# A change to a kernel

A Trainium2 kernel in raw Bass. Each change is traced through the code before it is run; then its result is given, and at the end why.

## The inputs

From the reference program:

~~~python
D_MODEL = 1024
BATCH = 1
SEQ = 256
DEPTH = 2
DEC_BATCH = 8
DEC_SEQ = 8
PAST_LEN = 2048
PAGE_SIZE = 128
D_RNN = D_MODEL
N_RNN_HEADS = 16
RNN_BLOCK = D_RNN // N_RNN_HEADS
RG_CONV_W = 4
RG_C = 8.0
D_CONV = D_MODEL
CC_CONV_W = 31
D_FF = 2816
N_EXPERTS = 8
TOP_K = 2
D_FF_EXPERT = 1408
N_DENSE = (DEPTH + 1) // 2
N_MOE = DEPTH // 2
D_IN = 2 * D_RNN + 2 * D_CONV + 2 * D_MODEL
EPS = 1e-6
kernel_name = "hybrid_rglru_conformer_adaln_moe_step"
_drawn_inputs = setup_inputs
def setup_inputs(seed: int = 0) -> dict:
    key = jax.random.key(seed)
    ks = iter(jax.random.split(key, 48))
    nrm = lambda shape, s: jax.random.normal(next(ks), shape, jnp.float32) * s
    D = D_MODEL
    u = jax.random.uniform(next(ks), (DEPTH, D_RNN), jnp.float32, 0.9, 0.999)
    a0 = u ** (1.0 / RG_C)
    rg_lambda = jnp.log(a0) - jnp.log1p(-a0)
    return {
        "x_prompt": nrm((BATCH, SEQ, D), 1.0),
        "x_sample": nrm((DEC_BATCH, DEC_SEQ, D), 1.0),
        "c_prompt": nrm((BATCH, D), 1.0),
        "c_sample": nrm((DEC_BATCH, D), 1.0),
        "state_rglru_h": nrm((DEPTH, DEC_BATCH, D_RNN), 0.5),
        "state_rglru_conv": nrm((DEPTH, DEC_BATCH, RG_CONV_W - 1, D_RNN), 1.0),
        "state_cconv": nrm((DEPTH, DEC_BATCH, CC_CONV_W - 1, D_CONV), 0.5),
        "ada_w": nrm((DEPTH, D, 6 * D), 0.5 * D ** -0.5),
        "ada_b": nrm((DEPTH, 6 * D), 0.02),
        "norm1_g": 1.0 + nrm((DEPTH, D), 0.02),
        "norm2_g": 1.0 + nrm((DEPTH, D), 0.02),
        "w_in": nrm((DEPTH, D, D_IN), D ** -0.5),
        "rg_conv_w": nrm((DEPTH, RG_CONV_W, D_RNN), RG_CONV_W ** -0.5),
        "rg_conv_b": nrm((DEPTH, D_RNN), 0.02),
        "rg_wa": nrm((DEPTH, N_RNN_HEADS, RNN_BLOCK, RNN_BLOCK), RNN_BLOCK ** -0.5),
        "rg_ba": nrm((DEPTH, D_RNN), 0.02),
        "rg_wx": nrm((DEPTH, N_RNN_HEADS, RNN_BLOCK, RNN_BLOCK), RNN_BLOCK ** -0.5),
        "rg_bx": nrm((DEPTH, D_RNN), 0.02),
        "rg_lambda": rg_lambda,
        "w_branch_a": nrm((DEPTH, D_RNN, D), D_RNN ** -0.5),
        "cc_dw_w": nrm((DEPTH, CC_CONV_W, D_CONV), CC_CONV_W ** -0.5),
        "cc_dw_b": nrm((DEPTH, D_CONV), 0.02),
        "cc_ln_g": 1.0 + nrm((DEPTH, D_CONV), 0.02),
        "cc_ln_b": nrm((DEPTH, D_CONV), 0.02),
        "w_branch_b": nrm((DEPTH, D_CONV, D), D_CONV ** -0.5),
        "b_branch_b": nrm((DEPTH, D), 0.02),
        "w_out": nrm((DEPTH, D, D), D ** -0.5),
        "ffn_w_gate": nrm((N_DENSE, D, D_FF), D ** -0.5),
        "ffn_w_up": nrm((N_DENSE, D, D_FF), D ** -0.5),
        "ffn_w_down": nrm((N_DENSE, D_FF, D), D_FF ** -0.5),
        "moe_router_w": nrm((N_MOE, D, N_EXPERTS), D ** -0.5),
        "moe_router_b": nrm((N_MOE, N_EXPERTS), 0.01),
        "moe_w_gate": nrm((N_MOE, N_EXPERTS, D, D_FF_EXPERT), D ** -0.5),
        "moe_w_up": nrm((N_MOE, N_EXPERTS, D, D_FF_EXPERT), D ** -0.5),
        "moe_w_down": nrm((N_MOE, N_EXPERTS, D_FF_EXPERT, D), D_FF_EXPERT ** -0.5),
        "final_norm_g": 1.0 + nrm((D,), 0.02),
    }
def setup_inputs(seed=0):
    import zlib
    import numpy as np
    out = dict(_drawn_inputs(seed))
    spreads = {}
    factors = {'rg_ba': 8.0, 'rg_bx': 3.862, 'final_norm_g': 2.953}
    for name, (base, spread) in spreads.items():
        noise = np.random.default_rng([zlib.crc32(name.encode()), seed]).standard_normal(out[name].shape)
        drawn = base * np.exp(spread * noise) if base else spread * noise
        out[name] = __import__('jax').numpy.asarray(drawn.astype(out[name].dtype))
    for name, factor in factors.items():
        out[name] = (out[name] * factor).astype(out[name].dtype)
    return out
~~~

## The kernel

This version passes the check below. Parts that the changes do not touch are left out, as marked.

~~~python
from contextlib import ExitStack
from functools import partial
import concourse.bass as bass
from concourse import mybir
F32 = mybir.dt.float32
F32R = mybir.dt.float32r
BF16 = mybir.dt.bfloat16
I32 = mybir.dt.int32
ALU = mybir.AluOpType
ACT = mybir.ActivationFunctionType
AX = mybir.AxisListType
P = 128
DEPTH = 2
D = 1024
NT = D // P
TP = 256
# ... lines 17 to 24 left out
NE = 8
FE = 1408
NFE = FE // P
# ... lines 28 to 46 left out
LOW_N = [sum(ON_POOL[k] == ON_POOL[c] and not PLAIN[k] for k in range(c + 1)) for c in range(NCHUNK)]
HI_N = [sum(not PLAIN[k] for k in range(c + 1)) for c in range(NCHUNK)]
ADA0_SLOT = (0, 1, 2, 3, 3, 0, 4, 0, 4, 0, 4, 4)
ADA0_AFTER = (0, 0, 0, 0, 4, 4, 5, 6, 7, 8, 9, 11)
ADA0_LANDED = tuple(16 * sum(ADA0_SLOT[u] == ADA0_SLOT[s] for u in range(s + 1)) for s in range(NSLICE))
ADA1_LANDED = tuple(16 * (sum(z == s % 2 for z in ADA0_SLOT) + s // 2 + 1) for s in range(NSLICE))
MCH = 8 * 352
MPER = 12
GW, DW = FE // 4, D // 4
# ... lines 56 to 62 stand in the diff
for _l in range(DEPTH):
    for _name, _w in (("n1g", NT), ("n2g", NT), ("rgw", KR * NT), ("rgb", NT), ("ba", NT), ("bx", NT),
                      ("lam", NT), ("ccw", KC * NT), ("ccb", NT), ("lng", NT), ("lnb", NT), ("bbb", NT),
                      ("adab", 48), ("h0", NT * NB)):
        _COL[_name, _l] = _n
        _n += _w
for _name, _w in (("fg", NT), ("c", NT * NSEQ), ("wr", NT * NE), ("br", NE)):
# ... lines 70 to 74 left out
for _name, _w in (("ident", P), ("tri", P), ("iota", P), ("sel", NSEQ), ("jlt", NE * NE), ("eidx", NE),
                  ("blk", NBLK)):
# ... lines 77 to 83 left out
def build(nc, stream, ada, moe, cols_d, cst_d, wrg_d, x_d, rc_d, cc_d, y_o, h_o, rc_o, cc_o):
    with ExitStack() as ctx:
# ... lines 86 to 88 left out
        def place(name, shape, dt, offset=None):
            size = 2 if dt == BF16 else 4
            for n in shape[1:]:
                size *= n
            if offset is None:
                offset = at[0]
                at[0] += (size + 31) // 32 * 32
            return nc.alloc_sbuf_tensor_at(name, shape, dt, offset=offset)
# ... lines 97 to 104 left out
        small = place("small", [P, 8, DEPTH, NT], F32)
        mod = [place(f"mod{l}", [P, 48, NSEQ], F32) for l in range(DEPTH)]
        assert at[0] - o_csil >= NG * DW * 4
# ... lines 108 to 115 left out
        nbi = place("nbi", [P, 2], I32)
        pick2 = place("pick2", [P, 2 * NSEQ], F32)
        ebi = place("ebi", [P, NBLK + NLAST], I32)
# ... lines 119 to 121 left out
        assert NSEQ * PC <= T
# ... lines 123 to 140 left out
        assert 2 * T * 4 <= 3072 and o_tmp + 3072 + NT * T * 4 <= o_ring
# ... lines 142 to 150 left out
        assert 2 * T * 4 + NT * NB * PC * 4 <= NT * T * 4
        prod = place("prod", [P, 2, NB // 2 * TS, KC], F32)
        assert at[0] <= 229344, at[0]
        h_hi = place("h_hi", [P, NF, T], F32R, o_arena)
        h_lo = place("h_lo", [P, NF, T], F32R, o_arena + NF * T * 4)
        assert o_arena + 2 * NF * T * 4 <= o_a
        NA = 4
        assert NA * 512 == 2 * D and o_arena + 49152 <= o_a
        adas = [[place(f"ada0_{i}", [P, NT, 512], F32, o) for i, o in enumerate(
# ... lines 160 to 164 left out
        o_e = o_arena + 2 * NT * FE * 4
        o_s = o_ring + 4 * NFE * DW * 4
        hn = place("hn", [P, NT, T], F32, o_xn)
        acc = place("acc", [P, NT, T], F32, o_xn)
        route = place("route", [P, 2560], F32, o_xn + 10240)
        gsil = place("gsil", [P, NG, GW], F32, o_xn + 10240)
        hT = place("hT", [P, NG, NFE, GS], F32, o_xn + 10240 + 4224)
        assert o_xn + 10240 + 2 * 4224 <= o_tmp
        hn_tok = place("hn_tok", [P, 3, D], F32, o_tmp)
        assert o_tmp + 3 * D * 4 <= o_ring
# ... lines 175 to 182 stand in the diff
        assert o_e + 5120 + 3840 + 704 <= 229344
        assert o_s + 3072 + 512 <= o_arena
        row = place("row", [P, 4, T], F32, o_e)
        wt = place("wt", [P, NG, T], F32, o_e + 5120)
        assert o_e + 5120 + 3840 <= 229344 and o_e >= o_v
        picked = place("picked", [P, NG, DW], F32, o_tmp)
        rows_d = nc.dram_tensor("token_rows", (T * 4, DW), F32, kind="Internal").ap()
        y = place("y", [P, NG, DW], F32, o_csil)
        ps = [ctx.enter_context(nc.psum_tensor(f"ps{i}", [P, 512], F32)) for i in range(8)]
        def col(name, l, i):
            n = _COL[name, l] if l is not None else _COL[name]
            return cols[:, bass.ds(n + i, 1)]
# ... lines 195 to 197 left out
        def ct(name, w):
            return cst[:, _CST[name]:_CST[name] + w]
        ident = ct("ident", P)
# ... lines 201 to 265 left out
        acc_zero = sem("acc_zero")
        m_done = sem("m_done")
# ... lines 268 to 270 left out
        rows_ready = sem("rows_ready")
        moe_step = sem("moe_step")
        rows_out = sem("rows_out")
        now_ready = sem("now_ready")
        now_seen = sem("now_seen")
        picked_landed = sem("picked_landed")
        xs_ready = sem("xs_ready")
        gsil_ready = sem("gsil_ready")
        hT_ready = sem("hT_ready")
        y_ready = sem("y_ready")
        wt_ready = sem("wt_ready")
        sc_done = sem("sc_done")
        acc_done = sem("acc_done")
# ... lines 284 to 298 left out
        def split_ready(e, c):
            if PLAIN[c]:
                e.wait_ge(chunk_done, c + 1)
            elif ON_POOL[c]:
# ... lines 303 to 315 left out
        def bank_free(e, c):
# ... lines 317 to 323 left out
            elif j < BB:
                e.wait_ge(evac_done, evac_n(p))
            elif j < WO:
                e.wait_ge(tm_made, NT * l + j - BB + 1)
            elif j < PER_LAYER:
                e.wait_ge(x_upd, 2 * NT * l + j - WO + 1)
            elif j % 2 == 0:
# ... lines 331 to 336 left out
        R_SEL, R_P, R_T, R_W, R_C, R_N, R_BASE = 0, 24, 48, 64, 88, 112, 144
# ... lines 338 to 340 left out
        R_S = 2440
        block = ctx.enter_context(nc.Block())
        @block.sync
        def _(e):
# ... lines 345 to 404 left out
            def fetch_gate(ex):
                for q in range(4):
                    e.dma_start(gbuf[:, q, :, :].rearrange("p k f -> p (k f)"), moe[ex * MPER + 2 * q]
                                ).then_inc(g_landed, 16)
            def fetch_up(ex):
                for q in range(4):
                    e.dma_start(ubuf[:, q, :, :].rearrange("p k f -> p (k f)"), moe[ex * MPER + 2 * q + 1]
                                ).then_inc(u_landed, 16)
            def fetch_down(ex):
                for q in range(4):
                    e.dma_start(dbuf[:, q, :, :].rearrange("p f d -> p (f d)"), moe[ex * MPER + 8 + q]
                                ).then_inc(d_landed, 16)
            e.wait_ge(out_done, DEPTH * STORES)
            e.wait_ge(m_ready, 2 * NT)
            fetch_gate(0)
            e.wait_ge(chunk_done, NCHUNK)
            fetch_down(0)
            e.wait_ge(stat_done, 8)
            fetch_up(0)
            for t, m in enumerate(TT):
                e.wait_ge(hn_part, 2 * t + 2)
# ... lines 426 to 450 stand in the diff
            e.wait_ge(out_done, DEPTH * STORES + 16 * NT)
        @block.gpsimd
        def _(e):
            e.memset(ones[:], 1.0).then_inc(const_ready, 1)
            e.memset(eps[:], EPS).then_inc(const_ready, 1)
            e.memset(csil[:], 0.0).then_inc(const_ready, 1)
            def low(a, b):
                for c in range(a, b):
# ... lines 459 to 462 left out
                    e.tensor_tensor(wlo[:, s, :], raw[:, s, :], whi[:, s, :].bitcast(F32), ALU.subtract
# ... lines 464 to 467 left out
            def product(l, h):
# ... lines 469 to 474 left out
                window = bass.AP(a.tensor, a.offset, [list(a.ap[0]), [PC + TS, NB // 2], [1, TS], [1, KC]])
# ... lines 476 to 502 left out
            e.wait_ge(norm_ready, NT)
            low(4, 9)
            mixer(0, 9)
            c1 = C_LAYER[1]
            e.wait_ge(chunk_done, c1)
            pads()
            e.wait_ge(norm_ready, 3 * NT)
# ... lines 510 to 517 stand in the diff
                e.wait_ge(now_ready, n + 1)
                e.sem_inc(now_seen, 1)
                for g in range(groups):
                    e.indirect_dma_start(out=picked[:, g, :], out_offset=None, in_=rows_d[:, :],
# ... lines 522 to 534 stand in the diff
                e.matmul(out, w[0], x2[0], start=start, stop=False)
                e.matmul(out, w[0], x2[1], start=False, stop=False)
                return e.matmul(out, w[1], x2[0], start=False, stop=stop)
            def wtile(s, u):
                return whi[:, s, u * P:(u + 1) * P], wlo[:, s, u * P:(u + 1) * P]
            def main(a, b, xs, ready=None):
                for c in range(a, b):
# ... lines 542 to 544 left out
                    for k in range(NT):
                        if ready is not None and c == a:
                            e.wait_ge(*ready(k))
# ... lines 548 to 563 left out
            def plain(a, b, buf, ready=None):
                for c in range(a, b):
# ... lines 566 to 568 left out
                    for k in range(NT):
                        if c == a and ready is not None:
                            e.wait_ge(*ready(k))
# ... lines 572 to 608 left out
            def spread_lanes(buf, done, bank):
                e.matmul(ps[bank][:, 0:T], ones[:], buf[:], start=True, stop=True).then_inc(done, 1)
# ... lines 611 to 614 left out
            e.sem_inc(ada_turned, 1)
# ... lines 616 to 623 left out
            for l in range(DEPTH):
# ... lines 625 to 679 left out
                if l == 0:
# ... lines 681 to 701 left out
                    for m in range(NT):
                        for k in range(NF - 4, NF):
# ... lines 704 to 709 left out
                            elif k == NF - 1:
# ... lines 711 to 713 left out
            for t, m in enumerate(TT):
                for k in range(NT):
                    n = _COL["wr"] + k * NE
                    mm = e.matmul(ps[0][0:m, t * NE:(t + 1) * NE], hn[:, k, t * P:t * P + m],
                                  cols[:, n:n + NE], start=k == 0, stop=k == NT - 1)
            mm.then_inc(r_pe, 1)
            for t, m in enumerate(TT):
# ... lines 721 to 726 left out
            for t in range(4):
                for u in range(3 if t == 0 else t):
                    w = ones[:] if t == 0 or u < t - 1 else ct("tri", P)
                    mm = e.matmul(ps[1][:, t * NE:(t + 1) * NE], w, sel[:, u * NE:(u + 1) * NE], start=u == 0,
# ... lines 731 to 733 left out
            for n in range(2):
                for t, m in enumerate(TT):
                    hit = R_HIT + (3 * n + t) * P
                    inn = R_IN + (3 * n + t) * NGRP
                    mm = e.matmul(ps[0][:, 0:NGRP], route[0:m, hit:hit + P], route[0:m, inn:inn + NGRP],
# ... lines 739 to 741 left out
            nbig = e.value_load(nbi[0:1, 0:1], min_val=NE - NLAST, max_val=NBLK)
            e.wait_ge(hn_part, 6)
            e.wait_ge(r_dve, 4)
            for t, m in enumerate(TT):
                for n in range(4):
                    bank, at_ = (2, n * 64) if t == 2 else (3 + 4 * (n // 2), n % 2 * TP + t * P)
                    mm = e.matmul(ps[bank][:, at_:at_ + m], route[0:m, R_V + 3 * n + t:R_V + 3 * n + t + 1].broadcast_to(
# ... lines 749 to 755 stand in the diff
                                      wt[32 * j:32 * j + 32, g, :], start=g == 0, stop=g == groups - 1)
                        if g == groups - 1:
                            mm.then_inc(sc_done, 1)
            def product(buf, g):
                for k in range(NT):
                    for j in range(4):
# ... lines 762 to 803 stand in the diff
            links = [0]
            def link(ins):
                links[0] += 1
                ins.then_inc(act_c, 1)
                e.wait_ge(act_c, links[0])
            def high(c):
# ... lines 810 to 816 left out
            def evac(c, out, func, **more):
                e.wait_ge(chunk_done, c + 1)
                e.activation(out, ps[c % RING][:, 0:T], func, **more).then_inc(evac_done, 1)
# ... lines 820 to 829 left out
            def square(n, i):
                if n == 4:
                    e.wait_ge(x_final, i + 1)
                elif n:
# ... lines 834 to 860 left out
            e.sem_inc(row_copied, 1)
            e.sem_inc(mod_copied, 1)
# ... lines 863 to 866 left out
            for l in range(DEPTH):
                link(e.activation(small[:, 0, l, :], cv("lam", l, NT), ACT.Abs))
            for l in range(DEPTH):
                e.activation(small[:, 1, l, :], small[:, 0, l, :], ACT.Exp, scale=-1.0).then_inc(csil_ready, 1)
# ... lines 871 to 875 left out
            for l in range(DEPTH):
# ... lines 877 to 894 left out
                for j in range(GB):
                    if j < XR and j % 2 == 0:
                        gate(j // 2)
                    elif XR <= j < GA:
                        short_in(j - XR)
                    elif j >= GA:
                        evac(b + j, sga[:, j - GA, :], ACT.Sigmoid)
                    high(b + j + RING)
                    if l == 0:
                        if j == 1:
                            ada_copy(NA)
                        elif j == 2:
                            mod_copy(0, NA)
                        elif j == 3:
                            ada_copy(NA + 1)
                        elif j < 28 and j % 4 == 1:
                            mod_copy(0, NA + 1 + (j - 4) // 4)
                        elif j < 28 and j % 4 == 3:
                            ada_copy(NA + 2 + (j - 4) // 4)
                    for i in RG_AT[l].get(j, ()):
                        for w, (buf, name) in enumerate(((ab, "ba"), (bb, "bx"))):
# ... lines 916 to 985 left out
                if l == 0:
# ... lines 987 to 996 left out
                            mod_copy(1, NSLICE + g)
                        if j == 3 and g < 11:
                            ada_copy(NSLICE + 1 + g)
                    mod_copy(1, 2 * NSLICE - 1)
                    for c in range(DN + RING, DN + NF):
                        high(c)
# ... lines 1003 to 1009 stand in the diff
            for t, m in enumerate(TT):
                for h in range(2):
                    e.activation(hn_tok[0:m, t, :].rearrange("p (j k c) -> p k j c", j=4, c=32)[:, 4 * h:4 * h + 4],
                                 ps[2 + 2 * t + h][0:m, :].rearrange("p (k j c) -> p k j c", j=4, c=32), ACT.Copy
                                 ).then_inc(hn_part, 1)
            e.wait_ge(routed, 1)
            nbig = e.value_load(nbi[0:1, 0:1], min_val=NE - NLAST, max_val=NBLK)
            e.wait_ge(r_pe, 5)
            e.activation(row[:, :, TP:T], ps[2][:, 0:4 * 64].rearrange("p (n t) -> p n t", n=4), ACT.Copy
                         ).then_inc(rows_ready, 1)
# ... lines 1020 to 1039 stand in the diff
        def _(e):
            links = [0]
            def link(ins):
                links[0] += 1
                ins.then_inc(dve_c, 1)
                e.wait_ge(dve_c, links[0])
            def low(n, out, hi, src):
                return e.tensor_tensor(out, src, hi.bitcast(F32), ALU.subtract)
# ... lines 1048 to 1099 left out
            def tap(out, src, w, b, k, acc, lag):
                if k == 0:
                    if conv_n[0]:
                        e.wait_ge(conv_step, conv_n[0] - (min(lag, 2) - 1))
                    ins = e.tensor_scalar(acc, src, w, b, ALU.mult, ALU.add)
                else:
                    e.wait_ge(conv_step, conv_n[0] - (lag - 1))
                    ins = e.scalar_tensor_tensor(out=out, in0=src, scalar=w, in1=acc, op0=ALU.mult, op1=ALU.add)
# ... lines 1108 to 1124 left out
            def short_pair(l, p):
# ... lines 1126 to 1135 left out
                e.sem_inc(xc_ready, 1)
# ... lines 1137 to 1150 left out
                e.wait_ge(mod_ready, 4 * l + (1 if b <= 16 else 4))
            def residual(l, k, i, src, last):
                part = samples(tmp[:, i % 2, :])
                e.tensor_tensor(part, samples(src), bc_t(mod[l][:, k + i, 1:]), ALU.mult).then_inc(dve_c, 1)
                links[0] += 1
                e.scalar_tensor_tensor(out=x[:, i, 0:TP], in0=src[:, 0:TP], scalar=mod[l][:, k + i, 0:1],
                                       in1=x[:, i, 0:TP], op0=ALU.mult, op1=ALU.add)
# ... lines 1158 to 1166 stand in the diff
            for q in range(4):
                e.tensor_copy(pick2[32 * q:32 * q + 32, NSEQ * (q % 2):NSEQ * (q % 2 + 1)],
                              cst[32 * q:32 * q + 32, _CST["sel"]:_CST["sel"] + NSEQ]).then_inc(pick2_ready, 1)
            e.wait_ge(csil_ready, 1 + DEPTH)
            lam2 = [small[:, k, :, :].rearrange("p l i -> p (l i)") for k in range(8)]
            link(e.tensor_scalar(lam2[2], lam2[1], 2.0, None, ALU.add))
# ... lines 1173 to 1181 left out
            for l in range(DEPTH):
                link(e.tensor_scalar(small[:, 7, l, :], cv("lam", l, NT), -1.0, 0.0, ALU.mult, ALU.max))
# ... lines 1184 to 1187 left out
            for l in range(DEPTH):
# ... lines 1189 to 1267 left out
                for p in range(4):
                    pair = v[:, 2 * p:2 * p + 2, :]
                    e.tensor_tensor(pair, pair, ps[4][:, 0:T].unsqueeze(1).broadcast_to([P, 2, T]), ALU.subtract
# ... lines 1271 to 1318 left out
                            e.wait_ge(down_done, i + 1)
                        else:
                            e.wait_ge(chunk_done, DN + NF)
                        residual(l, 40, i, ps[i][:, 0:T], x_upd)
            R = lambda off, n: route[:, off:off + n]
            S3 = lambda ap: ap.rearrange("p (t e) -> p t e", e=NE)
# ... lines 1325 to 1331 stand in the diff
            link(e.tensor_tensor(iota32[:].rearrange("p (q c) -> p q c", c=GS), ct("iota", P)[:, 0:GS].unsqueeze(
                1).broadcast_to([P, 4, GS]), ct("iota", P)[:, 0:GS].unsqueeze(1).broadcast_to([P, 4, GS]), ALU.max))
            link(e.tensor_scalar(segs[:], ct("iota", P)[:, 0:NGRP], float(GS), 1.0, ALU.mult, ALU.add))
            link(e.tensor_scalar(slotid[:], segs[:], pm, None, ALU.add))
            link(e.tensor_tensor(R(R_REL, P), ident, ct("iota", P), ALU.mult))
            link(e.tensor_reduce(lane[:, 0:1], R(R_REL, P), AX.X, ALU.add))
            link(e.tensor_tensor(lane[:, 4:5], lane[:, 0:1], pm, ALU.subtract))
            link(e.tensor_scalar(lane[:, 4:5], lane[:, 4:5], 1.0 / GS, None, ALU.mult))
            link(e.tensor_scalar(lane[:, 0:1], lane[:, 0:1], 4.0, None, ALU.mult))
            for t in (1, 2):
                ins = e.tensor_scalar(lane[:, t:t + 1], lane[:, 0:1], 4.0 * P * t, None, ALU.add)
            link(ins)
            link(e.tensor_scalar(R(R_S, 8), ct("eidx", NE), 1.0, None, ALU.min))
# ... lines 1345 to 1351 left out
            bc3 = lambda ap: ap.unsqueeze(2).broadcast_to([P, 3, NE])
            e.tensor_tensor(S3(pp), S3(pp), bc3(R(R_T, 3)), ALU.subtract).then_inc(r_dve, 1)
# ... lines 1354 to 1357 left out
            pj = S3(pp).unsqueeze(2).broadcast_to([P, 3, NE, NE])
            pe_ = S3(pp).unsqueeze(3).broadcast_to([P, 3, NE, NE])
            g4 = lambda ap: ap.rearrange("p (t e j) -> p t e j", e=NE, j=NE)
            link(e.tensor_tensor(g4(R(R_A, 192)), pj, pe_, ALU.is_gt))
            link(e.tensor_tensor(g4(R(R_B, 192)), pj, pe_, ALU.is_equal))
            before = ct("jlt", NE * NE)
            link(e.tensor_tensor(R(R_B, 192).rearrange("p (t m) -> p t m", t=3),
                                 R(R_B, 192).rearrange("p (t m) -> p t m", t=3),
                                 before.unsqueeze(1).broadcast_to([P, 3, NE * NE]), ALU.mult))
# ... lines 1367 to 1381 left out
            link(e.tensor_scalar(blocks, held, float(CAP), 1.0, ALU.is_gt, ALU.add))
            for n in (2 * CAP, 3 * CAP):
                link(e.scalar_tensor_tensor(out=blocks, in0=held, scalar=float(n), in1=blocks, op0=ALU.is_gt,
                                            op1=ALU.add))
            sq8 = lambda ap: ap.rearrange("p (e j) -> p e j", j=NE)
            by_e = lambda ap: ap.unsqueeze(1).broadcast_to([P, NE, NE])
            row8 = lambda ap: ap.unsqueeze(1).broadcast_to([P, 3, NE])
            small_, nsm, fin, big, cut, move = (R(R_S + 8 * q, 8) for q in range(1, 7))
            nbigf = R(R_S + 56, 1)
            link(e.scalar_tensor_tensor(out=small_, in0=blocks, scalar=-float(CAP), in1=held, op0=ALU.mult, op1=ALU.add))
            link(e.scalar_tensor_tensor(out=small_, in0=small_, scalar=float(NGL * GS - CAP), in1=R(R_S, 8), op0=ALU.is_le,
                                        op1=ALU.mult))
            link(e.tensor_tensor(sq8(R(R_A, 64)), by_e(small_), sq8(before), ALU.mult))
            link(e.tensor_reduce(nsm, sq8(R(R_A, 64)), AX.X, ALU.add))
            link(e.scalar_tensor_tensor(out=fin, in0=nsm, scalar=float(NLAST), in1=small_, op0=ALU.is_lt, op1=ALU.mult))
            link(e.tensor_tensor(big, blocks, fin, ALU.subtract))
            link(e.tensor_tensor(sq8(R(R_A, 64)), by_e(big), sq8(before), ALU.mult))
            e.tensor_reduce(nbigf, big, AX.X, ALU.add)
# ... lines 1400 to 1409 stand in the diff
            link(e.tensor_tensor(rank, rank, row8(cut), ALU.is_ge))
            link(e.tensor_tensor(rank, rank, row8(move), ALU.mult))
            link(e.tensor_tensor(S3(slot), S3(slot), rank, ALU.add))
            link(e.scalar_tensor_tensor(out=slot, in0=slot, scalar=1.0, in1=sel, op0=ALU.add, op1=ALU.mult))
            val = lambda n: R(R_V + 3 * n, 3)
            link(e.tensor_reduce(val(0), S3(slot), AX.X, ALU.max))
            link(e.tensor_reduce(val(1), S3(slot), AX.X, ALU.add))
            link(e.tensor_tensor(val(1), val(1), val(0), ALU.subtract))
            NS = NGRP
            d6 = R(R_D, 6 * NS).rearrange("p (q n) -> p q n", n=NS)
            link(e.tensor_tensor(d6, R(R_V, 6).unsqueeze(2).broadcast_to([P, 6, NS]),
                                 segs[:].unsqueeze(1).broadcast_to([P, 6, NS]), ALU.subtract))
            link(e.tensor_scalar(R(R_IN, 6 * NS), R(R_D, 6 * NS), 0.0, None, ALU.is_ge))
            link(e.scalar_tensor_tensor(out=R(R_IN, 6 * NS), in0=R(R_D, 6 * NS), scalar=float(GS),
                                        in1=R(R_IN, 6 * NS), op0=ALU.is_lt, op1=ALU.mult))
            link(e.tensor_tensor(R(R_X, 6 * NS), R(R_IN, 6 * NS), R(R_D, 6 * NS), ALU.mult))
            link(e.tensor_reduce(R(R_A, 6), R(R_X, 6 * NS).rearrange("p (q n) -> p q n", n=NS), AX.X, ALU.add))
            for q in range(6):
                ins = e.tensor_scalar(R(R_HIT + q * P, P), iota32[:], R(R_A + q, 1), lane[:, q % 3:q % 3 + 1],
# ... lines 1429 to 1438 stand in the diff
            link(e.tensor_reduce(R(R_T, NBLK), be, AX.X, ALU.add))
            link(e.tensor_scalar(R(R_T, NBLK), R(R_T, NBLK), -1.0, None, ALU.add))
            link(e.tensor_copy(ebi[:, 0:NBLK], R(R_T, NBLK)))
            of_last = R(R_REL, NLAST * NE).rearrange("p (i e) -> p i e", e=NE)
            link(e.tensor_tensor(small_, fin, ct("eidx", NE), ALU.mult))
            link(e.tensor_tensor(of_last, nsm.unsqueeze(1).broadcast_to([P, NLAST, NE]),
                                 ct("iota", P)[:, 0:NLAST].unsqueeze(2).broadcast_to([P, NLAST, NE]), ALU.is_equal))
            link(e.tensor_tensor(of_last, of_last, small_.unsqueeze(1).broadcast_to([P, NLAST, NE]), ALU.mult))
            link(e.tensor_reduce(R(R_T, NLAST), of_last, AX.X, ALU.add))
# ... lines 1448 to 1453 stand in the diff
                link(e.tensor_tensor(R(R_A, 24), R(R_A, 24), R(R_W, 24), ALU.mult))
                link(e.tensor_reduce(val(2 + n), S3(R(R_A, 24)), AX.X, ALU.add))
            e.sem_inc(r_dve, 1)
            def tokens(landed, groups):
                e.wait_ge(picked_landed, landed)
                for g in range(groups):
                    e.transpose(xg[:, g, :, :].rearrange("p k s -> p (k s)"), picked[:, g, :]).then_inc(xs_ready, 1)
            def follow(seen, at_, groups):
                e.wait_ge(xs_ready, seen)
                e.tensor_copy(now[:, 0:groups], source[:, bass.ds(at_, groups)]).then_inc(now_ready, 1)
            tokens(48, NG)
# ... lines 1465 to 1471 stand in the diff
                    number = slotid[:, bass.ds(at_ + g, 1)]
                    e.scalar_tensor_tensor(out=wt[:, g, :], in0=row[:, 0, :], scalar=number, in1=row[:, 2, :],
                                           op0=ALU.is_equal, op1=ALU.mult).then_inc(moe_step, 1)
                    e.scalar_tensor_tensor(out=part[:], in0=row[:, 1, :], scalar=number, in1=row[:, 3, :],
                                           op0=ALU.is_equal, op1=ALU.mult).then_inc(moe_step, 1)
                e.wait_ge(moe_step, step + 2 * groups)
                for g, part in enumerate((std, rstd, mean)[:groups]):
                    ins = e.tensor_tensor(wt[:, g, :], wt[:, g, :], part[:], ALU.add)
                ins.then_inc(wt_ready, 1)
            def turned(g):
                for j in range(4):
                    for r in range(4):
                        f, q = divmod(NFE * j + r, 4)
                        n = (NFE - 1 - r) // 4 + 1
# ... lines 1486 to 1521 stand in the diff
def kernel(**a):
    import numpy as np
    import concourse.bacc as bacc
    from concourse.bass_utils import run_bass_kernel_spmd
    a = {k: np.asarray(v) for k, v in a.items()}
    def tiles(w):
# ... lines 1528 to 1547 left out
    for x in range(NE):
# ... lines 1549 to 1560 left out
    pk.append(a["moe_router_w"][0].reshape(NT, P, NE).transpose(1, 0, 2).reshape(P, -1))
    pk.append(np.broadcast_to(a["moe_router_b"], (P, NE)))
# ... lines 1563 to 1567 left out
    e8 = np.arange(NE)
    rep = lambda r: np.broadcast_to(np.asarray(r, np.float32).reshape(1, -1), (P, np.size(r)))
    cst = np.concatenate([np.eye(P, dtype=np.float32), (f[:, None] < f[None, :]).astype(np.float32), rep(f), sel,
                          rep(e8[None, :] < e8[:, None]), rep(e8), rep(P * np.arange(NBLK))], 1)
    wrg = np.zeros((DEPTH, P, 2, NT, P), np.float32)
    for w, n in enumerate(("rg_wa", "rg_wx")):
# ... lines 1574 to 1583 left out
    ins = [nc.dram_tensor("in_" + k, v.shape, F32, kind="ExternalInput").ap() for k, v in arrays.items()]
    shapes = dict(y=(P, NT, T), h=(DEPTH, P, NT, NSEQ), rc=(DEPTH, P, NT, NSEQ, PR), cc=(DEPTH, P, NT, NSEQ, PC))
    outs = [nc.dram_tensor("out_" + k, s, F32, kind="ExternalOutput").ap() for k, s in shapes.items()]
# ... lines 1587 to 1594 left out
~~~

## The check

Each version is built for the chip and then run in the instruction-level simulator with its race detector on. The run must end, and the outputs must be finite and agree with the reference within bounds. A version can fail by a data race, a semaphore race, a deadlock, NaN or inf, wrong values, a read of memory that it has not written, or a refusal by the build. The simulator fills memory that was never written with NaN and refuses most reads of bytes that still belong to an earlier tile.

## Change 1, to the kernel above

~~~diff
--- before.py
+++ after.py
@@ -56,7 +56,14 @@
 CAP, NG, GS = 96, 3, 32
 NBLK = 14
 NLAST, NGL = 3, 2
-NGRP = NBLK * NG + NLAST * NGL
+NGRP = NLAST * NGL + NBLK * NG
+HEAD = (("big", 0), ("small", 0), ("big", 1), ("big", 2), ("small", 1), ("big", 3))
+BIGS = sum(kind == "big" for kind, _ in HEAD)
+WIDTH = {"big": NG, "small": NGL}
+HEAD_G = [sum(WIDTH[kind] for kind, _ in HEAD[:n]) for n in range(len(HEAD) + 1)]
+HEAD_SRC = [i * NGL if kind == "small" else NLAST * NGL + i * NG for kind, i in HEAD]
+OFF_N, OFF_G = len(HEAD) - BIGS, HEAD_G[-1] - NG * BIGS
+assert NE - NLAST > BIGS and HEAD[0] == ("big", 0) and HEAD[-1][0] == "big"
 TT = (128, 128, 64)
 _COL = {}
 _n = 0
@@ -175,8 +182,8 @@
         xg = place("xg", [P, NG, NT, GS], F32, o_s)
         slotid = place("slotid", [P, NGRP], F32, o_s + 3072)
         blk96 = place("blk96", [P, NBLK], F32, o_s + 3072 + 192)
-        source = place("source", [P, NGRP], I32, o_s + 3072 + 256)
-        now = place("now", [P, NG], I32, o_s + 3072 + 448)
+        source = place("source", [P, NGRP + NG], I32, o_s + 3072 + 256)
+        now = place("now", [P, NG], I32, o_s + 3072 + 464)
         lane = place("lane", [P, 8], F32, o_s + 3072 + 480)
         iota32 = place("iota32", [P, P], F32, o_e + 5120 + 3840)
         segs = place("segs", [P, NGRP], F32, o_e + 5120 + 3840 + 512)
@@ -426,25 +433,23 @@
                 e.dma_start(rows_d[t * 4 * P:(t * P + m) * 4, :].rearrange("(p j) d -> p (j d)", j=4), hn_tok[0:m, t, :]
                             ).then_inc(rows_out, 16)
             e.wait_ge(routed, 1)
+            def fetch(at_, done):
+                ex = e.value_load(ebi[0:1, at_], min_val=0, max_val=NE - 1)
+                e.wait_ge(m_done, done[0])
+                fetch_gate(ex)
+                e.wait_ge(m_done, done[1])
+                fetch_up(ex)
+                e.wait_ge(m_done, done[2])
+                fetch_down(ex)
+            for n in range(1, len(HEAD)):
+                kind, i = HEAD[n]
+                at_ = i if kind == "big" else NBLK + i
+                past, made = WIDTH[HEAD[n - 1][0]], 3 * HEAD_G[n]
+                fetch(slice(at_, at_ + 1), (made - 2 * past, made - past, made))
             nbig = e.value_load(nbi[0:1, 0:1], min_val=NE - NLAST, max_val=NBLK)
-            with e.Fori(1, nbig) as b:
-                ex = e.value_load(ebi[0:1, bass.ds(b, 1)], min_val=0, max_val=NE - 1)
-                e.wait_ge(m_done, b * 9 - 6)
-                fetch_gate(ex)
-                e.wait_ge(m_done, b * 9 - 3)
-                fetch_up(ex)
-                e.wait_ge(m_done, b * 9)
-                fetch_down(ex)
-            past = e.value_load(nbi[0:1, 1:2], min_val=NE - NLAST - 1, max_val=NBLK - 1)
-            for i in range(NLAST):
-                ex = e.value_load(ebi[0:1, NBLK + i:NBLK + i + 1], min_val=0, max_val=NE - 1)
-                free = (3, 6, 9) if i == 0 else (9 + 6 * i - 4, 9 + 6 * i - 2, 9 + 6 * i)
-                e.wait_ge(m_done, past * 9 + free[0])
-                fetch_gate(ex)
-                e.wait_ge(m_done, past * 9 + free[1])
-                fetch_up(ex)
-                e.wait_ge(m_done, past * 9 + free[2])
-                fetch_down(ex)
+            with e.Fori(BIGS, nbig) as b:
+                fetch(bass.ds(b, 1), [b * 9 + (3 * OFF_G - 3 * q) for q in (2, 1, 0)])
+            fetch(slice(NBLK + NLAST - 1, NBLK + NLAST), [nbig * 9 + (3 * OFF_G - 3 * q) for q in (2, 1, 0)])
             for i in range(NT):
                 e.wait_ge(y_out, i + 1)
                 e.dma_start(y_o[:, i, :], acc[:, i, :]).then_inc(out_done, 16)
@@ -510,8 +515,6 @@
             low(c1 + 4, c1 + 10)
             mixer(1, 10)
             e.wait_ge(m_ready, 2 * NT)
-            e.memset(y[:], 0.0).then_inc(acc_zero, 1)
-            e.memset(wt[:], 0.0).then_inc(acc_zero, 1)
             e.wait_ge(r_pe, 2)
             e.memset(acc[:], 0.0).then_inc(acc_zero, 1)
             def pick(n, groups):
@@ -522,13 +525,13 @@
                                          in_offset=bass.IndirectOffsetOnAxis(ap=now[:, g:g + 1], axis=0)
                                          ).then_inc(picked_landed, 16)
             e.wait_ge(rows_out, 48)
-            pick(0, NG)
+            for n, (kind, _) in enumerate(HEAD):
+                pick(n, WIDTH[kind])
             e.wait_ge(routed, 1)
             nbig = e.value_load(nbi[0:1, 0:1], min_val=NE - NLAST, max_val=NBLK)
-            with e.Fori(0, nbig) as b:
-                pick(b + 1, NG)
-            for i in range(1, NLAST):
-                pick(nbig + i, NGL)
+            with e.Fori(BIGS, nbig) as b:
+                pick(b + OFF_N, NG)
+            pick(nbig + OFF_N, NG)
         @block.tensor
         def _(e):
             def split_mm(out, w, x2, start, stop):
@@ -749,7 +752,8 @@
                         [m, P]), ident[0:m, 0:m], start=True, stop=True)
             mm.then_inc(r_pe, 1)
             def scatter(n, h, groups):
-                e.wait_ge(acc_done, n * 8 + 4 * (h + 2))
+                if not (h == 0 and isinstance(n, int) and n == 1):
+                    e.wait_ge(acc_done, n * 8 + (4 * h - 8))
                 for g in range(groups):
                     for j in range(4):
                         mm = e.matmul(ps[4 + j][:, 0:T], y[32 * j:32 * j + 32, g, h * P:(h + 1) * P],
@@ -762,42 +766,44 @@
                         mm = e.matmul(ps[g][32 * j:32 * j + 32, 0:GW], xg[:, g, k, :], buf[:, j, k, :],
                                       start=k == 0, stop=k == NT - 1)
                 mm.then_inc(m_done, 1)
-            def expert(n, tokens, groups, done, before, ready):
+            def expert(n, before, groups, past):
                 e.wait_ge(g_landed, n * 64 + 64)
                 for g in range(groups):
-                    e.wait_ge(y_ready, before + (g + 1))
-                    e.wait_ge(xs_ready, tokens)
+                    if past:
+                        e.wait_ge(y_ready, before + (min(g + 1, past) - past))
+                    elif g == 2:
+                        e.wait_ge(rows_ready, 1)
+                    e.wait_ge(xs_ready, before + (g + 1))
                     product(gbuf, g)
-                    if g < 2:
-                        if g == 0:
-                            e.wait_ge(y_ready, before + ready)
-                            e.wait_ge(wt_ready, n + 1)
-                        scatter(n, g, ready)
+                    if past and g == 0:
+                        e.wait_ge(y_ready, before)
+                        e.wait_ge(wt_ready, n)
+                        scatter(n, 0, past)
                 e.wait_ge(u_landed, n * 64 + 64)
                 for g in range(groups):
-                    e.wait_ge(gsil_ready, done + (g + 1))
+                    e.wait_ge(gsil_ready, before + (g + 1))
                     product(ubuf, g)
+                if past:
+                    scatter(n, 1, past)
                 e.wait_ge(d_landed, n * 64 + 64)
                 for g in range(groups):
-                    e.wait_ge(hT_ready, done + (g + 4))
+                    e.wait_ge(hT_ready, before + (g + 1))
                     for f in range(NFE):
                         for j in range(4):
                             mm = e.matmul(ps[g][32 * j:32 * j + 32, 0:DW], hT[:, g, f, :], dbuf[:, j, f, :],
                                           start=f == 0, stop=f == NFE - 1)
                     mm.then_inc(m_done, 1)
-            e.wait_ge(rows_ready, 3)
-            e.wait_ge(acc_zero, 2)
-            with e.Fori(0, nbig) as b:
-                expert(b, b * 3 + 3, NG, b * 3, b * 3, NG)
-            expert(nbig, nbig * 3 + 3, NGL, nbig * 3, nbig * 3, NG)
-            for i in range(1, NLAST):
-                expert(nbig + i, nbig * 3 + (3 + 2 * i), NGL, nbig * 3 + 2 * i, nbig * 3 + (1 + 2 * i), NGL)
-            end = nbig + NLAST
-            e.wait_ge(y_ready, nbig * 3 + (3 + 2 * NLAST))
-            e.wait_ge(wt_ready, end + 1)
+            for n, (kind, _) in enumerate(HEAD):
+                expert(n, HEAD_G[n], WIDTH[kind], WIDTH[HEAD[n - 1][0]] if n else 0)
+            with e.Fori(BIGS, nbig) as b:
+                expert(b + OFF_N, b * 3 + OFF_G, NG, NG)
+            expert(nbig + OFF_N, nbig * 3 + OFF_G, NGL, NG)
+            end = nbig + (OFF_N + 1)
+            e.wait_ge(y_ready, nbig * 3 + (OFF_G + NGL))
+            e.wait_ge(wt_ready, end)
             scatter(end, 0, NGL)
             scatter(end, 1, NGL)
-            e.wait_ge(acc_done, end * 8 + 16)
+            e.wait_ge(acc_done, end * 8)
             norm(4)
         @block.scalar
         def _(e):
@@ -1003,7 +1009,6 @@
                     load_sqrt()
                     for m in range(1, NT):
                         square(2, m - 1)
-            e.sem_inc(y_ready, NG)
             e.wait_ge(r_dve, 1)
             e.activation(route[:, R_P:R_P + 24], route[:, R_P:R_P + 24], ACT.Exp).then_inc(r_act, 1)
             e.wait_ge(r_pe, 2)
@@ -1020,20 +1025,22 @@
             for h in range(2):
                 e.activation(row[:, 2 * h:2 * h + 2, 0:TP], ps[3 + 4 * h][:].rearrange("p (n t) -> p n t", n=2),
                              ACT.Copy).then_inc(rows_ready, 1)
-            def expert(n, groups, made, before):
+            def expert(n, before, made, groups, past):
                 for g in range(groups):
                     e.wait_ge(m_done, made + (g + 1))
-                    e.wait_ge(hT_ready, before + (g + 1))
+                    if past:
+                        e.wait_ge(hT_ready, before + (min(g + 1, past) - past))
                     e.activation(gsil[:, g, :], ps[g][:, 0:GW], ACT.Silu).then_inc(gsil_ready, 1)
-                e.wait_ge(sc_done, n * 8 + 8)
+                if past:
+                    e.wait_ge(sc_done, n * 8)
                 for g in range(groups):
                     e.wait_ge(m_done, made + (2 * groups + g + 1))
                     e.activation(y[:, g, :], ps[g][:, 0:DW], ACT.Copy).then_inc(y_ready, 1)
-            with e.Fori(0, nbig) as b:
-                expert(b, NG, b * 9, b * 3)
-            expert(nbig, NGL, nbig * 9, nbig * 3)
-            for i in range(1, NLAST):
-                expert(nbig + i, NGL, nbig * 9 + 6 * i, nbig * 3 + (1 + 2 * i))
+            for n, (kind, _) in enumerate(HEAD):
+                expert(n, HEAD_G[n], 3 * HEAD_G[n], WIDTH[kind], WIDTH[HEAD[n - 1][0]] if n else 0)
+            with e.Fori(BIGS, nbig) as b:
+                expert(b + OFF_N, b * 3 + OFF_G, b * 9 + 3 * OFF_G, NG, NG)
+            expert(nbig + OFF_N, nbig * 3 + OFF_G, nbig * 9 + 3 * OFF_G, NGL, NG)
             load_sqrt()
             norm_std(4)
         @block.vector
@@ -1158,9 +1165,6 @@
                 e.wait_ge(dve_c, links[0])
                 e.tensor_tensor(samples(x[:, i, :]), samples(x[:, i, :]), part, ALU.add
                                 ).then_inc(last, 1)
-            e.sem_inc(acc_done, NT)
-            e.sem_inc(hT_ready, NG)
-            e.sem_inc(wt_ready, 1)
             e.memset(pick2[:], 0.0).then_inc(pick2_ready, 1)
             e.wait_ge(x_in, 48)
             e.wait_ge(pick2_ready, 1)
@@ -1325,7 +1329,7 @@
             bias = cv("br", None, NE).unsqueeze(1).broadcast_to([P, 3, NE])
             pm = R(R_V + 12, 1)
             rest = R(R_REL, GS)
-            link(e.tensor_scalar(blk96[:], ct("blk", NBLK), CAP / P, None, ALU.mult))
+            link(e.tensor_scalar(blk96[:], ct("blk", NBLK), CAP / P, float(NLAST * NGL * GS), ALU.mult, ALU.add))
             link(e.tensor_reduce(rest, ident.rearrange("p (q c) -> p c q", c=GS), AX.X, ALU.add))
             link(e.tensor_tensor(rest, rest, ct("iota", P)[:, 0:GS], ALU.mult))
             link(e.tensor_reduce(pm, rest, AX.X, ALU.add))
@@ -1400,10 +1404,9 @@
             e.tensor_scalar(cut, big, float(CAP), None, ALU.mult)
             link(e.tensor_reduce(R(R_BASE, 8), sq8(R(R_A, 64)), AX.X, ALU.add))
             e.tensor_tensor(move, R(R_BASE, 8), big, ALU.add)
-            link(e.tensor_scalar(R(R_BASE, 8), R(R_BASE, 8), float(CAP), None, ALU.mult))
-            link(e.tensor_scalar(move, move, nbigf, -float(CAP), ALU.subtract, ALU.mult))
+            link(e.tensor_scalar(R(R_BASE, 8), R(R_BASE, 8), float(CAP), float(NLAST * NGL * GS), ALU.mult, ALU.add))
+            link(e.tensor_scalar(move, move, -float(CAP), -float(NLAST * NGL * GS), ALU.mult, ALU.add))
             link(e.scalar_tensor_tensor(out=move, in0=nsm, scalar=float(NGL * GS), in1=move, op0=ALU.mult, op1=ALU.add))
-            link(e.tensor_tensor(move, move, fin, ALU.mult))
             slot = R(R_C, 24)
             rank = S3(R(R_N + 8, 24))
             e.tensor_tensor(S3(slot), rank, row8(R(R_BASE, 8)), ALU.add)
@@ -1429,10 +1432,9 @@
                                       ALU.is_equal, ALU.mult)
             ins.then_inc(r_dve, 1)
             e.wait_ge(r_pe, 4)
-            link(e.tensor_scalar(source[:], ps[0][:, 0:NS], lane[:, 4:5], None, ALU.add))
-            e.tensor_copy(now[:], source[:, 0:NG]).then_inc(now_ready, 1)
-            e.tensor_copy(nbi[:, 0:1], nbigf)
-            link(e.tensor_scalar(nbi[:, 1:2], nbigf, -1.0, None, ALU.add))
+            link(e.tensor_scalar(source[:, 0:NS], ps[0][:, 0:NS], lane[:, 4:5], None, ALU.add))
+            e.tensor_copy(now[:], source[:, HEAD_SRC[0]:HEAD_SRC[0] + NG]).then_inc(now_ready, 1)
+            link(e.tensor_copy(nbi[:, 0:1], nbigf))
             be = R(R_REL, NBLK * NE).rearrange("p (b e) -> p b e", e=NE)
             link(e.tensor_tensor(be, R(R_BASE, 8).unsqueeze(1).broadcast_to([P, NBLK, NE]),
                                  blk96[:].unsqueeze(2).broadcast_to([P, NBLK, NE]), ALU.is_le))
@@ -1448,6 +1450,8 @@
             link(e.tensor_copy(ebi[:, NBLK:NBLK + NLAST], R(R_T, NLAST)))
             e.sem_inc(routed, 1)
             nbig = e.value_load(nbi[0:1, 0:1], min_val=NE - NLAST, max_val=NBLK)
+            S_END = NLAST * NGL
+            link(e.tensor_copy(source[:, bass.ds(nbig * 3 + S_END, NG)], source[:, S_END - NGL:S_END - NGL + NG]))
             for n in range(2):
                 link(e.tensor_tensor(S3(R(R_A, 24)), S3(slot), val(n).unsqueeze(2).broadcast_to([P, 3, NE]),
                                      ALU.is_equal))
@@ -1465,7 +1469,7 @@
             def add(n, h):
                 for j in range(4):
                     i = 2 * j + h
-                    e.wait_ge(sc_done, n * 8 + (4 * h + j + 1))
+                    e.wait_ge(sc_done, n * 8 + (4 * h + j - 7))
                     e.tensor_tensor(acc[:, i, :], acc[:, i, :], ps[4 + j][:, 0:T], ALU.add).then_inc(acc_done, 1)
             def weights(at_, groups, step):
                 for g, part in enumerate((std, rstd, mean)[:groups]):
@@ -1486,36 +1490,36 @@
                         blocks_ = gsil[32 * j:32 * j + 32, g, :].rearrange("p (i c) -> p i c", c=GS)[:, r:NFE:4, :]
                         ins = e.transpose(hT[32 * q:32 * q + 32, g, f:f + n, :], blocks_)
                 ins.then_inc(hT_ready, 1)
-            def hidden(groups, made, done, step):
+            def hidden(groups, made, done):
                 for g in range(groups):
                     e.wait_ge(m_done, made + (groups + g + 1))
                     e.wait_ge(gsil_ready, done + (g + 1))
                     e.tensor_tensor(gsil[:, g, :], gsil[:, g, :], ps[g][:, 0:GW], ALU.mult).then_inc(moe_step, 1)
-                    e.wait_ge(moe_step, step + (2 * groups + g + 1))
+                    e.wait_ge(moe_step, made + (g + 1))
                     turned(g)
-            e.wait_ge(acc_zero, 3)
+            def expert(n, before, made, groups, src, past, more):
+                if more:
+                    follow(before + groups, *more)
+                if past:
+                    add(n, 0)
+                hidden(groups, made, before)
+                if more:
+                    tokens(before * 16 + 16 * (groups + more[1]), more[1])
+                if past:
+                    add(n, 1)
+                weights(src, groups, made + groups)
+            e.wait_ge(acc_zero, 1)
             e.wait_ge(rows_ready, 3)
-            with e.Fori(0, nbig) as b:
-                follow(b * 3 + 3, b * 3 + 3, NG)
-                add(b, 0)
-                add(b, 1)
-                weights(b * 3, NG, b * 9)
-                hidden(NG, b * 9, b * 3, b * 9)
-                tokens(b * 48 + 96, NG)
-            for i in range(NLAST):
-                n = nbig + i
-                if i < NLAST - 1:
-                    follow(nbig * 3 + (3 + 2 * i), nbig * 3 + 2 * (i + 1), NGL)
-                add(n, 0)
-                add(n, 1)
-                weights(nbig * 3 + 2 * i, NGL, nbig * 9 + 6 * i)
-                hidden(NGL, nbig * 9 + 6 * i, nbig * 3 + 2 * i, nbig * 9 + 6 * i)
-                if i < NLAST - 1:
-                    tokens(nbig * 48 + (48 + 32 * (i + 1)), NGL)
-            end = nbig + NLAST
+            for n, (kind, _) in enumerate(HEAD):
+                more = (HEAD_SRC[n + 1], WIDTH[HEAD[n + 1][0]]) if n + 1 < len(HEAD) else (S_END + BIGS * NG, NG)
+                expert(n, HEAD_G[n], 3 * HEAD_G[n], WIDTH[kind], HEAD_SRC[n], WIDTH[HEAD[n - 1][0]] if n else 0, more)
+            with e.Fori(BIGS, nbig) as b:
+                expert(b + OFF_N, b * 3 + OFF_G, b * 9 + 3 * OFF_G, NG, b * 3 + S_END, NG, (b * 3 + (S_END + NG), NG))
+            expert(nbig + OFF_N, nbig * 3 + OFF_G, nbig * 9 + 3 * OFF_G, NGL, S_END - NGL, NG, None)
+            end = nbig + (OFF_N + 1)
             add(end, 0)
             add(end, 1)
-            e.wait_ge(acc_done, end * 8 + 16)
+            e.wait_ge(acc_done, end * 8)
             for i in range(NT):
                 residual(1, 40, i, acc[:, i, :], x_final)
             norm(4, False)
~~~

### Trace

1. Hunks in order.
- Constants: `HEAD`, `HEAD_G`, `HEAD_SRC`, `OFF_N`, `OFF_G`.
- Places: `source` widened, `now` moved 16 bytes.
- Sync: weight fetches through `fetch`, waits on `m_done`.
- Pool: memsets of `y` and `wt` dropped; picks for HEAD, then a loop, then one of `NG`.
- PE: `scatter` offset, new `expert`, waits on `rows_ready` 3 and `acc_zero` 2 dropped.
- ACT: `y_ready` pre-increment dropped, new `expert`.
- DVE: three pre-increments dropped; slot arithmetic, `source` tail copy, `nbi[:,1]` dropped, new `expert` order.

2. Constants. Widths 3,2,3,3,2,3 give `HEAD_G` = 0,3,5,8,11,13,16. `HEAD_SRC` = 6,0,9,12,2,15. `BIGS`=4, `OFF_N`=2, `OFF_G`=16-12=4. At loop start b=4: n=6 and before=16, both matching. The last small has n=nbig+2 and before=3·nbig+4, giving 3·nbig+6 groups in all. The assert 5>4 keeps the loop's range from being empty.

3. Places. `source` is 51·4=204 bytes at +256, ending +460. `now` is 12 bytes at +464, ending +476. `lane` starts at +480. Disjoint.

4. Slots. Is the new order, small groups at 0..5 and blocks from 6, consistent? Base is 96·(blocks before)+192. For a moved token the slot should be rank-96·big+64·nsm, so move must be -(base+big)·96-192+64·nsm. The code scales by -96, adds -192, then adds `nsm`·64. It reads the unscaled `R_BASE` before the scaling line. Equal.
The dropped `move * fin`: for an expert without a final block `cut`=96·blocks, which is at least held and so above every selected rank; unselected tokens are zeroed by `sel`. `blk96` is 96·b+192, compared with a base of the same offset, so `ebi` is unchanged. Expert 0 is excluded from the small ones by `R(R_S, 8)`, so block 0 is still expert 0, as `fetch_gate(0)` assumes. All values are small integers in fp32.

5. `source` tail. `source[:, bass.ds(nbig * 3 + S_END, NG)]` receives columns 4,5,6. The largest index is 14·3+6+3=51, inside the tile. The last loop trip asks for (nbig-1)·3+9=3·nbig+6, which is that copy: the last small's two groups plus a valid extra one. HEAD's last `more` is column 18, block 4, which exists since nbig≥5. Source columns 4..6 never overlap the destination (≥21). The copy is linked before any read. Closed.

6. Picks. `now_ready` is 1 initially and one more per `follow`; `pick(n)` waits n+1. Widths agree: HEAD's own, then `NG` for each loop trip and for the last small. May `now` or `picked` be overwritten early? `follow` waits `xs_ready` = before+groups, the transposes of the current tokens, and those followed `picked_landed`, so the DMAs have finished reading `now` and the transposes have finished with `picked`. For n=1, `follow` in expert 0 waits 3, then `tokens` waits 0+16·(3+2)=80 = 48+32. In the loop b=4: (16+3+3)·16=352 = 22 groups. These are whole totals.

7. `xg` reuse. `tokens` for n+1 follows `hidden(n)`, whose last wait is made+2·groups, all up products. PE has then finished reading `xg`. Closed.

8. Fetches. For n=1: past 3, made 9, waits 3, 6, 9: gate, up and down of expert 0. n=2: past 2, made 15: 11, 13, 15; expert 1 covers 10..15, gates ending at 11. Loop b=4: made 48, waits 42, 45, 48, with past=3 always; the last small also follows a big. Totals of `g_landed` match n·64+64.

9. PSUM banks 0..2. Expert 0, g=0 and 1: banks 0 and 1 last served routing, read on DVE before `tokens(48, NG)`; `xs_ready` 1 and 2 come after. g=2 waits `rows_ready` 1, the ACT copy out of `ps[2]`. Later: n=1 (before 3, past 3) waits `y_ready` 1 and 2. n=2 (before 5, past 2) waits 4, 5, 5; bank 2 was emptied at 3. Up waits `gsil_ready`, down waits `hT_ready`, per group. Closed.

10. Banks 4..7. `scatter(1,0)` has no `acc_done` wait (the value would be 0). Can it hit bank 7 while ACT still copies `row`? It waits `wt_ready` 1, and DVE's first `weights` stands after `e.wait_ge(rows_ready, 3)`. Earlier readers of 4..6 were closed by `hn_part` 6. Next, (1,1) waits 4, (2,0) waits 8. `add(1,0)` waits `sc_done` 1..4, `add(1,1)` 5..8. At the end, `acc_done` is 8·(nbig+3) = `end * 8`. Counts hold.

11. `y` and `wt` without memset. Is anything read unwritten? Expert 0 has past=0 and scatters nothing. `scatter(n, h, past)` reads only the previous expert's widths; ACT wrote `y[:, g, :]` on all partitions and DVE wrote `wt[:, g, :]`, under `y_ready` = before and `wt_ready` = n. Rewrites: ACT's `y` waits `sc_done` n·8, and DVE's `weights` follows `add(n, 1)`, which waits the same. `acc` is still memset and DVE waits `acc_zero` 1, now the only increment printed.

12. `gsil` and `hT` overlay `route`. Could dropping PE's `rows_ready` wait let ACT write `gsil` too soon? The first `m_done` needs `xs_ready` 1, after `e.sem_inc(r_dve, 1)` on DVE, and PE's own reads of `route` precede it on PE. Later `gsil[:, g]` rewrites wait `hT_ready` through the previous expert's group g. Closed.

13. `moe_step`. Per expert `hidden` adds groups, then `weights` adds 2·groups. Waits are made+g+1 and (made+groups)+2·groups = made+3·groups. With made=3·before the next expert starts right. The scratch tiles are read only after that wait.

14. Cycle check for n. PE: gate 0, scatter 0, other gates, up, scatter 1, down. DVE: follow, add 0, hidden, tokens, add 1, weights. ACT: silu, wait `sc_done`, y. Scatter 0 needs `weights(n-1)`, which needs scatter 1 of n-1, already issued. Scatter 1 needs add 0, which needs scatter 0. Down needs `hidden`, which precedes the DMA-bound `tokens`. `tokens` needs Pool, whose pick needs only `now_ready`; `routed` is incremented before DVE's expert loop. No cycle. PE's final waits use 3·nbig+6 and `end`, both reached.

15. Build. Negative additions such as `n * 8 + (4 * h - 8)` on register values are new, but `b * 9 - 6` stood before; dynamic slices keep the old form with in-range bounds. Other waits on `acc_zero`, if any, are in lines left out.

16. Forecast: no fault found. The riskiest new access is `scatter(1, 0)` into bank 7 without PE's old `rows_ready` wait; it is closed by `wt_ready` behind DVE's `e.wait_ge(rows_ready, 3)`. A pass is expected, with hidden lines the residual risk.

Verdict before the run: it passes the check (chance of passing: 86 in 100).

### Result

The version was refused by the build.

~~~text
AssertionError: SBUF tensor now_113 offset=127280 not aligned to 32
  line 1591, in kernel: build(nc, *ins, *outs)
  line 186, in build: now = place("now", [P, NG], I32, o_s + 3072 + 464)
  line 103, in place: return nc.alloc_sbuf_tensor_at(name, shape, dt, offset=offset)
~~~

## Trying a fix

The build stops in `place("now", [P, NG], I32, o_s + 3072 + 464)`: its offset 127280 is 3977·32 + 16, and the allocator wants multiples of 32. Change 1 set this off. Step 3 of the trace checked only that the byte ranges are disjoint. The widened `source` is 51·4 = 204 bytes from +256, so it ends at +460. The old place +448 would overlap it, the next aligned one, +480, is `lane`, and `lane` ends at the asserted limit +512. The five tensors, each rounded up to 32 bytes, need 544 bytes, so shifting one inside the 512 cannot work. A repair can keep `source` wide and give `now` 12 bytes elsewhere. `nbi` is `[P, 2]`, 8 bytes, but `place` reserves 32. Widening it to eight int32 columns costs no space and leaves three for `now`. The other offsets printed in this block, +0, +192, +256 and +480, are aligned.

~~~diff
--- before.py
+++ after.py
@@ -121,5 +121,5 @@
         rclast = place("rclast", [P, NT, NSEQ, PR], F32)
         rc_stage = place("rc_stage", [P, NT, NB, PR], F32, o_rclast)
-        nbi = place("nbi", [P, 2], I32)
+        nbi = place("nbi", [P, 8], I32)
         pick2 = place("pick2", [P, 2 * NSEQ], F32)
         ebi = place("ebi", [P, NBLK + NLAST], I32)
@@ -184,5 +184,5 @@
         blk96 = place("blk96", [P, NBLK], F32, o_s + 3072 + 192)
         source = place("source", [P, NGRP + NG], I32, o_s + 3072 + 256)
-        now = place("now", [P, NG], I32, o_s + 3072 + 464)
+        now = nbi[:, 4:4 + NG]
         lane = place("lane", [P, 8], F32, o_s + 3072 + 480)
         iota32 = place("iota32", [P, P], F32, o_e + 5120 + 3840)
~~~

`nbi` still takes 32 bytes, so no later offset moves, and `now` becomes columns 4 to 6 of an aligned tensor of the same dtype. Column 0 holds the count and shares no byte with them, so its loads cannot race with writes of `now`. The slices `now[:, 0:groups]` and `now[:, g:g + 1]` keep their form. The new risks are an overlay in left-out lines and a later fault, such as a bound check on dynamic slices at the largest `b`. Chance of passing: 72 in 100.

The patched version failed with a data race.

~~~text
RaceCondition: Single-core race (core 0)
WRITE(std_60) without proper synchronization with prior op READ(std_60) which is DVE instruction #1854, but this WRITE is only synchronized with DVE instructions through #1845.
Prior Instruction I-15704 : DVE TensorTensor wait:S[moe_step]>=R[DVE_tmp_15701] out=[dt.float32@wt_117_set:[[960, 128], [1, 320]]] in=[dt.float32@wt_117_set:[[960, 128], [1, 320]], dt.float32@std_60_set:[[320, 128], [1, 320]]] op=AluOpType.add 
Current Instruction I-12366 : ACT Activation out=[dt.float32@std_60_set+319:[[320, 128], [1, 1]]] in=[dt.float32@eps_53_set:[[1, 128], [1, 1]], 0, 1, 0] func=ActivationFunctionType.Sqrt 
~~~

### A second try, on top of the first

The run shows that the alignment fault is gone and that a race it hid now shows. ACT's `Sqrt` activation, likely `load_sqrt()` before `norm_std(4)`, writes the last column of `std` while the DVE add at #1854, `wt[:, g, :]` plus `part[:]` with `part` = `std`, may still read it; ACT is ordered only through DVE #1845. Before the change `weights` stood ahead of `hidden`, so `hT_ready`, the down products and `m_done` carried that read to ACT's last `y`. Change 1 puts `weights` last in DVE's `expert`, and ACT's `sc_done` and `m_done` waits cover only older work. The repair can order ACT behind the last `weights`. Its `wt_ready` increment comes once per expert: 6 in HEAD, nbig - 4 in the loop, 1 after, so nbig + 3. One wait before `load_sqrt()` keeps the new order, and covers `norm_std(4)`.

~~~diff
--- before.py
+++ after.py
@@ -1042,4 +1042,5 @@
                 expert(b + OFF_N, b * 3 + OFF_G, b * 9 + 3 * OFF_G, NG, NG)
             expert(nbig + OFF_N, nbig * 3 + OFF_G, nbig * 9 + 3 * OFF_G, NGL, NG)
+            e.wait_ge(wt_ready, nbig + (OFF_N + 1))
             load_sqrt()
             norm_std(4)
~~~

The awaited increment sits on the last add of the last `weights`, behind the add that reads `std` on the same engine, so both are ordered before the write. The count nbig + 3 equals PE's `end` and is the final total, so no later increment can disturb the wait. DVE then needs only PE's scatters and ACT work already issued, so no cycle forms. A further race from the new order, or wrong values, remains the risk. Chance of passing: 84 in 100.

The patched version passed the check.

The run confirms both patches together in the simulator: the build accepts `now` inside `nbi`, and the race on `std` is gone. The patched version was not run on a chip. The wait cures the race and keeps the new order; it only holds ACT's `load_sqrt()` back until DVE's last `weights` is done. Linking that write to `load_sqrt()`, whose body is left out, was a guess. The printed lines show no further place to mend.

## Why change 1 failed

Two rules decide the case. The allocator `alloc_sbuf_tensor_at` wants the start of each tensor it places to be a multiple of 32: `place` rounds only a place it picks itself, and passes a given offset on unrounded. A slice of a placed tensor, such as the new `now`, is not bound by this. Before the change +448 = 14·32 met it. An engine may write a buffer only behind another engine's last read of it. Before the change the down products that ACT awaited stood behind `weights`, through `hT_ready`.

On a chip. The build refuses this version, so no program exists and nothing reaches a chip.

The trace in hindsight. Step 3 tested only overlap and took any free byte range as a legal start. Step 15, the build check, looked at register arithmetic and slices and never returned to the moved offset. The printed code held the warning: `place` rounds its own allocations to 32, and the offsets printed in this block before the change, 192, 256, 448 and 480, are all multiples of 32.

A small slip stands in step 5: with `nbig` = 14 the tail copy ends at exclusive bound 51, so the last column is 50, not 51. The conclusion there holds.

The second fault lay beyond the last expert. Step 13 followed the scratch tiles on DVE alone, and step 14 ended ACT at y. Neither asked what ACT does next, though `load_sqrt()` and `norm_std(4)` stand right after its last `expert`, and `weights` had moved behind `hidden`. The body of `load_sqrt` is left out, but `std`, a scratch tile of `weights` whose name returns in `norm_std`, was reason to ask. Step 16 named `scatter(1, 0)` into bank 7 as the riskiest new access; the run of the patched version reported nothing there.

To carry over. When a change moves an SBUF tensor to a hand-written offset in this kernel, check that the offset is a multiple of 32 as well as that its bytes are free, because `place` does not round an offset given to it. When it moves work later on one engine, follow the buffers of that work past the loop's end on the other engines.
